# A change to a kernel

A Trainium2 kernel in raw Bass. Each change is traced through the code before it is run; then its result is given, and at the end why.

## The inputs

From the reference program:

~~~python
D_MODEL = 1024
BATCH = 1
SEQ = 2048
DEPTH = 2
BLOCK = 128
MLA_HEADS = 6
MLA_Q_RANK = 192
MLA_KV_RANK = 128
MLA_NOPE = 64
MLA_ROPE = 32
MLA_V = 64
DIFF_HEADS = 4
DIFF_QK = 32
DIFF_V = 64
SWA_HEADS = 6
SWA_KV_HEADS = 2
SWA_DIM = 64
WINDOW = 128
W_MLA = MLA_HEADS * MLA_V
W_DIFF = DIFF_HEADS * DIFF_V
W_SWA = SWA_HEADS * SWA_DIM
D_MIX = W_MLA + W_DIFF + W_SWA
IN_SIZES = (MLA_Q_RANK, MLA_KV_RANK, MLA_ROPE,
            DIFF_HEADS * 2 * DIFF_QK, DIFF_HEADS * 2 * DIFF_QK, W_DIFF,
            W_SWA, SWA_KV_HEADS * SWA_DIM, SWA_KV_HEADS * SWA_DIM,
            D_MIX)
D_IN = sum(IN_SIZES)
REL_BUCKETS = 32
REL_MAX_DIST = 128
BIAS_HEADS = DIFF_HEADS + SWA_HEADS
ROPE_THETA = 10000.0
DEEPNORM_ALPHA = (2 * DEPTH) ** 0.25
DEEPNORM_BETA = (8 * DEPTH) ** -0.25
kernel_name = "hymba_style_mla_diff_swa_encoder"
_drawn_inputs = setup_inputs
def setup_inputs(seed: int = 0) -> dict:
    key = jax.random.key(seed)
    ks = jax.random.split(key, 14)
    f32 = jnp.float32
    nrm = lambda k, shape, sc: jax.random.normal(k, shape, f32) * sc
    return {
        "x": nrm(ks[0], (BATCH, SEQ, D_MODEL), 1.0),
        "w_in": nrm(ks[1], (DEPTH, D_MODEL, D_IN), D_MODEL ** -0.5),
        "mla_q_norm": 1.0 + nrm(ks[2], (DEPTH, MLA_Q_RANK), 0.02),
        "mla_kv_norm": 1.0 + nrm(ks[3], (DEPTH, MLA_KV_RANK), 0.02),
        "mla_w_uq": nrm(ks[4], (DEPTH, MLA_Q_RANK, MLA_HEADS * (MLA_NOPE + MLA_ROPE)), MLA_Q_RANK ** -0.5),
        "mla_w_ukv": nrm(ks[5], (DEPTH, MLA_KV_RANK, MLA_HEADS * (MLA_NOPE + MLA_V)), MLA_KV_RANK ** -0.5),
        "diff_lambda": nrm(ks[6], (DEPTH, 4, DIFF_QK), 0.1),
        "diff_subln": 1.0 + nrm(ks[7], (DEPTH, DIFF_V), 0.02),
        "swa_sink": nrm(ks[8], (DEPTH, SWA_HEADS), 0.5),
        "rel_bias": nrm(ks[9], (REL_BUCKETS, BIAS_HEADS), 0.3),
        "w_out": nrm(ks[10], (DEPTH, D_MIX, D_MODEL), DEEPNORM_BETA * D_MIX ** -0.5),
        "ln_g": 1.0 + nrm(ks[11], (DEPTH, D_MODEL), 0.02),
        "ln_b": nrm(ks[12], (DEPTH, D_MODEL), 0.02),
    }
def setup_inputs(seed=0):
    import zlib
    import numpy as np
    out = dict(_drawn_inputs(seed))
    spreads = {}
    factors = {'mla_q_norm': 8.0,
     'mla_kv_norm': 8.0,
     'mla_w_uq': 3.834,
     'mla_w_ukv': 3.647,
     'diff_lambda': 8.0,
     'diff_subln': 8.0,
     'swa_sink': 64.0,
     'rel_bias': 4.791}
    for name, (base, spread) in spreads.items():
        noise = np.random.default_rng([zlib.crc32(name.encode()), seed]).standard_normal(out[name].shape)
        drawn = base * np.exp(spread * noise) if base else spread * noise
        out[name] = __import__('jax').numpy.asarray(drawn.astype(out[name].dtype))
    for name, factor in factors.items():
        out[name] = (out[name] * factor).astype(out[name].dtype)
    return out
~~~

## The kernel

This version passes the check below. Parts that the changes do not touch are left out, as marked.

~~~python
import math
from contextlib import ExitStack
import numpy as np
import concourse.bass as bass
from concourse import mybir
ALU = mybir.AluOpType
ACT = mybir.ActivationFunctionType
F32 = mybir.dt.float32
F32R = mybir.dt.float32r
AX = mybir.AxisListType
ds = bass.ds
DEPTH = 2
SEQ = 2048
D = 1024
P = 128
KD = D // P
NB = SEQ // P
CH = 512
NCH = SEQ // CH
MLA_HEADS, Q_RANK, KV_RANK, NOPE, ROPE, DV = 6, 192, 128, 64, 32, 64
DIFF_HEADS, DIFF_QK = 4, 32
SWA_HEADS, SWA_KV, SWA_DIM, WINDOW = 6, 2, 64, 128
GRP = SWA_HEADS // SWA_KV
D_MIX = (MLA_HEADS + DIFF_HEADS + SWA_HEADS) * DV
REL_BUCKETS, REL_MAX_DIST = 32, 128
BIAS_HEADS = DIFF_HEADS + SWA_HEADS
ALPHA = float((2 * DEPTH) ** 0.25)
MLA_SCALE = 1.0 / math.sqrt(NOPE + ROPE)
# ... lines 29 to 32 left out
N_RAW, N_SPLIT = 14, 8
N_TILES = N_RAW + N_SPLIT
V_HEADS = MLA_HEADS + DIFF_HEADS + SWA_KV
REL_W = 4 * P - 1
def lam_init(layer):
    return 0.8 - 0.6 * math.exp(-0.3 * layer)
def build(nc, x, w_in, q_norm, kv_norm, w_uq, w_uk, w_uv, lam_vecs, subln, sink, rel_bias,
          w_out, ln_g, ln_b, c_ident, c_rope, c_onehot, c_window, c_sides, c_blocks, c_rows,
          c_pairs, out):
    dram = lambda name, shape: nc.dram_tensor(name, shape, F32).ap()
    skew_d = dram("skew_d", (BIAS_HEADS, P * REL_W))
    band_d = dram("band_d", (BIAS_HEADS, 2, P, 3 * P))
    band_f_d = dram("band_f_d", (SWA_HEADS, P, 3 * P))
    side_d = dram("side_d", (DIFF_HEADS, 32, SEQ))
    block_d = dram("block_d", (32, SEQ))
    raw_d = dram("raw_d", (N_RAW, P, SEQ))
    split_d = dram("split_d", (2, N_SPLIT * P, SEQ))
    mq_d = dram("mq_d", (MLA_HEADS, 2, NOPE + ROPE, SEQ))
    mk_d = dram("mk_d", (MLA_HEADS, 2, NOPE, SEQ))
    kr_d = dram("kr_d", (2, ROPE, SEQ))
    v_d = dram("v_d", (V_HEADS, P, NB, DV))
    o_d = dram("o_d", (D_MIX, SEQ))
    x1_d = dram("x1_d", (SEQ, D))
    with ExitStack() as top:
        ident = top.enter_context(nc.sbuf_tensor("ident", [P, P], F32))
        ident_r = top.enter_context(nc.sbuf_tensor("ident_r", [P, P], F32R))
        ones = top.enter_context(nc.sbuf_tensor("ones", [P, P], F32))
        psum = top.enter_context(nc.psum_tensor("psum", [P, 8, 512], F32))
        shared = (nc, top, ident, ident_r, ones, psum)
        bias_tables(shared, rel_bias, c_ident, c_onehot, c_window, c_sides, c_blocks, c_rows,
                    skew_d, band_d, band_f_d, side_d, block_d)
        for layer in range(DEPTH):
            src = x if layer == 0 else x1_d
            dst = out if layer == DEPTH - 1 else x1_d
# ... lines 67 to 74 stand in the diff
            output_projection(shared, layer, src, raw_d, o_d, subln, w_out, ln_g, ln_b, c_pairs, dst)
def stage(shared, name):
    nc = shared[0]
    ctx = ExitStack()
    used = []
    def sem(n):
        used.append(nc.alloc_semaphore(f"{name}_{n}"))
        return used[-1]
    def clear():
        nc.clear_and_free_semaphores(used)
        nc.all_engine_barrier()
    ctx.callback(clear)
    sb = lambda n, shape, dt=F32: ctx.enter_context(nc.sbuf_tensor(f"{name}_{n}", shape, dt))
    two = lambda n: [sem(f"{n}{b}") for b in range(2)]
    return ctx, sb, sem, two
def bias_tables(shared, rel_bias, c_ident, c_onehot, c_window, c_sides, c_blocks, c_rows,
                skew_d, band_d, band_f_d, side_d, block_d):
    nc, top, ident, ident_r, ones, psum = shared
    ctx, sb, sem, two = stage(shared, "tab")
    with ctx:
        onehot = sb("onehot", [REL_BUCKETS, REL_W])
        table = sb("table", [REL_BUCKETS, BIAS_HEADS])
        spread = sb("spread", [REL_BUCKETS, BIAS_HEADS, P])
        by_rel = sb("by_rel", [P, BIAS_HEADS, REL_W])
        tiles = sb("tiles", [P, BIAS_HEADS, 3 * P])
        tiles_hi = sb("tiles_hi", [P, BIAS_HEADS, 3 * P], F32R)
        tiles_lo = sb("tiles_lo", [P, BIAS_HEADS, 3 * P], F32R)
        window = sb("window", [P, 3 * P])
        sides = sb("sides", [32, 2, SEQ])
        rows = sb("rows", [32, 2])
        far = sb("far", [32, 2, BIAS_HEADS])
        acc = sb("acc", [32, SEQ])
        acc_hi = sb("acc_hi", [32, SEQ], F32R)
        side = sb("side", [32, DIFF_HEADS, SEQ], F32R)
        blocks = sb("blocks", [32, SEQ])
        blocks_r = sb("blocks_r", [32, SEQ], F32R)
        loaded, spread_ready, rel_psum, rel_ready, skewed, toeplitz = (
            sem(n) for n in ("loaded", "spread_ready", "rel_psum", "rel_ready", "skewed", "toeplitz"))
        masked, tiles_ready, side_ready, stored, chain, ones_set = (
            sem(n) for n in ("masked", "tiles_ready", "side_ready", "stored", "chain", "ones_set"))
        scales = [1.0 / DIFF_SCALE] * DIFF_HEADS + [1.0 / SWA_SCALE] * SWA_HEADS
        with nc.Block() as block:
            @block.sync
            def _(sp):
                for dst, src in ((ident[:, :], c_ident), (onehot[:, :], c_onehot), (table[:, :], rel_bias),
                                 (window[:, :], c_window), (sides[:, :, :], c_sides),
                                 (blocks[:, :], c_blocks), (rows[:, :], c_rows)):
                    sp.dma_start(dst, src).then_inc(loaded, 16)
                for n, bucket in enumerate((REL_BUCKETS // 2 - 1, REL_BUCKETS - 1)):
# ... lines 124 to 136 left out
                sp.dma_start(band_d[:, 0].rearrange("h p n -> p h n"), tiles_hi[:, :, :].bitcast(F32)
                             ).then_inc(stored, 16)
                sp.dma_start(band_d[:, 1].rearrange("h p n -> p h n"), tiles_lo[:, :, :].bitcast(F32)
                             ).then_inc(stored, 16)
                sp.wait_ge(side_ready, DIFF_HEADS + 1)
                sp.dma_start(side_d.rearrange("h r n -> r h n"), side[:, :, :].bitcast(F32)).then_inc(stored, 16)
                sp.dma_start(block_d, blocks_r[:, :].bitcast(F32)).then_inc(stored, 16)
                sp.wait_ge(stored, 80)
            @block.gpsimd
            def _(pool):
                nc.gpsimd.memset(ones[:, :], 1.0).then_inc(ones_set, 1)
            @block.tensor
            def _(pe):
                pe.wait_ge(spread_ready, 1)
                for h in range(BIAS_HEADS):
                    if h >= 8:
                        pe.wait_ge(rel_ready, h - 7)
                    nc.tensor.matmul(psum[:, h % 8, 0:REL_W], spread[:, h, :], onehot[:, :],
                                     start=True, stop=True).then_inc(rel_psum, 1)
            @block.scalar
            def _(act):
                for h in range(BIAS_HEADS):
                    act.wait_ge(rel_psum, h + 1)
                    nc.scalar.activation(by_rel[:, h, :], psum[:, h % 8, 0:REL_W], ACT.Copy,
                                         scale=scales[h]).then_inc(rel_ready, 1)
            @block.vector
            def _(dve):
                dve.wait_ge(loaded, 16 * 9)
                dve.wait_ge(ones_set, 1)
                for h in range(BIAS_HEADS):
                    last = nc.vector.tensor_scalar(spread[:, h, :], ones[0:REL_BUCKETS, :], table[:, h:h + 1],
                                                   None, ALU.mult)
                last.then_inc(spread_ready, 1)
                nc.vector.tensor_copy(ident_r[:, :], ident[:, :])
                nc.vector.tensor_copy(blocks_r[:, :], blocks[:, :]).then_inc(side_ready, 1)
                n = 0
                for h in range(DIFF_HEADS):
# ... lines 174 to 176 left out
                    nc.vector.scalar_tensor_tensor(acc[:, :], sides[:, 1, :], far[:, 1, h:h + 1], acc[:, :],
                                                   ALU.mult, ALU.add).then_inc(chain, 1)
                    dve.wait_ge(chain, n + 2)
                    nc.vector.tensor_copy(acc_hi[:, :], acc[:, :]).then_inc(chain, 1)
                    dve.wait_ge(chain, n + 3)
                    nc.vector.tensor_scalar(acc[:, :], acc[:, :], rows[:, 0:1], None, ALU.mult).then_inc(chain, 1)
                    dve.wait_ge(chain, n + 4)
                    nc.vector.scalar_tensor_tensor(side[:, h, :], acc_hi[:, :], rows[:, 1:2], acc[:, :],
                                                   ALU.mult, ALU.add).then_inc(side_ready, 1)
# ... lines 186 to 188 left out
                for h in range(DIFF_HEADS, BIAS_HEADS):
                    last = nc.vector.tensor_tensor(tiles[:, h, :], tiles[:, h, :], window[:, :], ALU.add)
                last.then_inc(masked, 1)
# ... lines 192 to 196 left out
def input_projection(shared, layer, x, w_in, raw_d, split_d):
    nc, top, ident, ident_r, ones, psum = shared
    ctx, sb, sem, two = stage(shared, f"in{layer}")
    with ctx:
# ... lines 201 to 210 left out
        hi_stored, lo_stored = sem("hi_stored"), sem("lo_stored")
        x_turned, x_hi_ready, x_lo_ready = sem("x_turned"), sem("x_hi_ready"), sem("x_lo_ready")
        w_hi_ready, w_lo_ready, h_psum = sem("w_hi_ready"), sem("w_lo_ready"), sem("h_psum")
        act_out, dve_out = sem("act_out"), sem("dve_out")
        w_tiles = w_in[layer]
        half = SEQ // 2
# ... lines 217 to 221 left out
        with nc.Block() as block:
            @block.sync
            def _(sp):
# ... lines 225 to 270 left out
            def _(pool):
                pool.sem_inc(h_psum, 2)
                with pool.Fori(0, N_TILES // 2) as i:
                    for b in range(2):
                        pool.wait_ge(w_loaded[b], i * 16 + 16)
                        pool.wait_ge(h_psum, i * 2 + (b + 1))
                        nc.gpsimd.tensor_tensor(w_hi[:, b], w_raw[:, b], ones[:, :].unsqueeze(1).broadcast_to(
                            [P, KD, P]), ALU.mult).then_inc(w_hi_ready, 1)
                        pool.wait_ge(w_hi_ready, i * 2 + (b + 1))
                        nc.gpsimd.tensor_tensor(w_lo[:, b], w_raw[:, b], w_hi[:, b], ALU.subtract
                                                ).then_inc(w_lo_ready, 1)
# ... lines 282 to 364 left out
def latent_projection(shared, layer, raw_d, q_norm, kv_norm, w_uq, w_uk, w_uv, c_rope,
                      mq_d, mk_d, kr_d, v_d):
    nc, top, ident, ident_r, ones, psum = shared
    ctx, sb, sem, two = stage(shared, f"lat{layer}")
    QW = MLA_HEADS * (NOPE + 2 * ROPE)
    RANK_B = Q_RANK - P
# ... lines 371 to 374 left out
    JOBS = [("kr", None, slice(2 * ROPE, 3 * ROPE))] + [("nope", t, slice(0, P)) for t in range(3)]
    JOBS += [("rot", None, slice(0, P)), ("rot", None, slice(0, 2 * ROPE))] + [("key", 6 + t, slice(0, P)) for t in range(3)]
    DVE_OPS = ["kr_a", "kr_b", "lo0", "lo1", "lo2", "lo3", "a0", "b0", "a1", "b1", "lo4", "lo5", "lo6", "lo7", "lo8"]
    after = {name: n + 1 for n, name in enumerate(DVE_OPS)}
    freed = ["lo1", "lo2", "lo3", "a0", "b0", "b1", "lo6", "lo7", "lo8"]
    with ctx:
# ... lines 381 to 428 left out
        with nc.Block() as block:
# ... lines 430 to 464 left out
            def _(pool):
# ... lines 466 to 492 left out
            def _(pe):
                def turn_values(t):
                    pe.wait_ge(vt_loaded, 16 * (t + 1))
                    for q in range(4):
# ... lines 497 to 499 left out
                        for b in range(4):
                            last = nc.tensor.transpose(psum[:, n % 2, b * P:(b + 1) * P],
                                                       vt[:, (4 * q + b) * P:(4 * q + b + 1) * P], ident[:, :])
                        last.then_inc(v_psum, 1)
                turn_values(0)
                pe.wait_ge(sq_ready, 2)
                for b in range(NB):
                    at = slice(b * P, (b + 1) * P)
                    nc.tensor.matmul(psum[:, 2, b:b + 1], squares[:, 0, at], ones[:, 0:1], start=True, stop=False)
                    last = nc.tensor.matmul(psum[:, 2, b:b + 1], squares[0:RANK_B, 1, at], ones[0:RANK_B, 0:1],
                                            start=False, stop=True)
                last.then_inc(sums, 1)
                pe.wait_ge(sq_ready, 3)
                for b in range(NB):
                    last = nc.tensor.matmul(psum[:, 3, b:b + 1], squares[:, 0, b * P:(b + 1) * P], ones[:, 0:1],
                                            start=True, stop=True)
                last.then_inc(sums, 1)
                turn_values(1)
                turn_values(2)
                for n in range(2 * NB // 4):
# ... lines 520 to 522 left out
                    last = nc.tensor.matmul(psum[:, 4 + n % 4, :], ones[:, :],
                                            diag[:, n % 2].rearrange("p a n -> p (a n)"), start=True, stop=True)
                    last.then_inc(spread, 1)
                for t, (col, kind) in enumerate(TILES):
# ... lines 527 to 529 left out
                    if kind == "q":
                        pe.wait_ge(wq_ready, 4)
                        w_h, w_l, blocks = wq_hi, wq_lo, ((0, 0, P), (1, 1, RANK_B))
                    else:
                        pe.wait_ge(wk_ready, 2)
                        w_h, w_l, blocks = wk_hi, wk_lo, ((2, 0, P),)
# ... lines 536 to 540 left out
                    for n, (w, x_, (b, wb, rows)) in enumerate(terms):
                        for k in range(NCH):
                            last = nc.tensor.matmul(psum[:, 4 * (t % 2) + k, :], w[0:rows, wb, col:col + P],
                                                    x_[0:rows, b, k * CH:(k + 1) * CH],
                                                    start=(n == 0), stop=(n == len(terms) - 1))
                    last.then_inc(proj, 1)
                for b in range(NB):
                    pe.wait_ge(dve_done, after["lo7"]) if b < 4 else pe.wait_ge(v_out, 4 * N_VT + b - 3)
                    at = slice(b * P, (b + 1) * P)
                    for n, (x_, w) in enumerate(((hi, wk_hi), (lo, wk_hi), (hi, wk_lo))):
                        last = nc.tensor.matmul(psum[:, 4 + b % 4, 0:MLA_HEADS * DV], x_[:, 2, at], w[:, 1, :],
                                                start=(n == 0), stop=(n == 2))
                    last.then_inc(v_psum, 1)
            @block.scalar
            def _(act):
                def copy_values(t):
                    if t >= 1:
                        act.wait_ge(v_stored, 16 * t)
                    for q in range(4):
                        n = 4 * t + q
                        act.wait_ge(v_psum, n + 1)
                        nc.scalar.activation(v_turned[:, :, 4 * q:4 * q + 4, :], psum[:, n % 2, :].rearrange(
                            "p (b h d) -> p h b d", b=4, d=DV), ACT.Copy).then_inc(v_out, 1)
# ... lines 564 to 571 left out
                for n in range(3):
                    act.wait_ge(normed, n + 1)
                    nc.scalar.activation(hi[c_rows[n], n, :], c[c_rows[n], n, :], ACT.Copy).then_inc(hi_ready, 1)
                rot_n = 0
                for j, (kind, tile, rows) in enumerate(JOBS):
                    if j >= 2:
                        act.wait_ge(out_stored[j % 2], stored_after[j - 1][j % 2])
                    if tile is None:
                        rot_n += 1
                        act.wait_ge(rotated, rot_n)
                        src = (rot_a if rot_n != 3 else rot2_a)[rows]
                    else:
                        act.wait_ge(proj, tile + 1)
                        src = flat(tile, rows)
                    nc.scalar.activation(out_hi[rows, j % 2, :], src, ACT.Copy).then_inc(act_hi, 1)
                for b in range(NB):
                    n = 4 * N_VT + b
                    act.wait_ge(v_psum, n + 1)
                    nc.scalar.activation(v_mla[:, :, b, :], psum[:, 4 + b % 4, 0:MLA_HEADS * DV].rearrange(
                        "p (h d) -> p h d", d=DV), ACT.Copy).then_inc(v_out, 1)
            @block.vector
            def _(dve):
                for n, (rank, over) in enumerate(NORMS):
                    dve.wait_ge(sums, n + 1)
                    nc.vector.tensor_scalar(means[:, n * NB:(n + 1) * NB], psum[:, 2 + n, 0:NB], over, 1e-6,
                                            ALU.mult, ALU.add).then_inc(means_ready, 1)
                dve.wait_ge(inv_ready, 1)
                def diags(first):
                    for n in range(first, first + NB):
                        if n >= 8 and n % 4 == 0:
                            dve.wait_ge(spread, n // 4 - 1)
                        nc.vector.tensor_scalar(diag[:, n // 4 % 2, n % 4, :], ident[:, :], inv[:, n:n + 1], None,
                                                ALU.mult).then_inc(diag_ready, 1)
                def apply(n):
                    nc.vector.scalar_tensor_tensor(c[c_rows[n], n, :], psum[c_rows[n], 4:8, :].rearrange(
                        "p a n -> p (a n)"), gains[c_rows[n], n:n + 1], c[c_rows[n], n, :], ALU.mult, ALU.mult
# ... lines 608 to 610 left out
                    nc.vector.tensor_tensor(lo[c_rows[n], n, :], c[c_rows[n], n, :], hi[c_rows[n], n, :],
                                            ALU.subtract).then_inc(lo_ready, 1)
                diags(0)
                dve.wait_ge(spread, NB // 4)
                apply(0)
                apply(1)
                diags(NB)
                split(0)
                split(1)
                dve.wait_ge(spread, 2 * NB // 4)
                apply(2)
                kr = JOBS[0][2]
                partner = slice(kr.stop, kr.stop + ROPE)
                nc.vector.tensor_tensor(rot_a[kr], c[kr, 1, :], cos[kr, :], ALU.mult).then_inc(dve_done, 1)
                nc.vector.tensor_tensor(rot_b[kr], c[partner, 1, :], sin[partner, :], ALU.mult).then_inc(dve_done, 1)
                split(2)
                def job_lo(j):
                    kind, tile, rows = JOBS[j]
                    dve.wait_ge(act_hi, j + 1)
                    src = flat(tile, rows) if tile is not None else (rot2_a if j == 5 else rot_a)[rows]
                    nc.vector.tensor_tensor(out_lo[rows, j % 2, :], src, out_hi[rows, j % 2, :], ALU.subtract
                                            ).then_inc(dve_done, 1)
                for j in range(4):
                    job_lo(j)
                dve.wait_ge(proj, R1 + 1)
                nc.vector.tensor_tensor(rot_a[:, :], flat(R1), cos[:, :], ALU.mult).then_inc(dve_done, 1)
                dve.wait_ge(proj, S1 + 1)
                nc.vector.tensor_tensor(rot_b[:, :], flat(S1), sin[:, :], ALU.mult).then_inc(dve_done, 1)
                dve.wait_ge(proj, RS2 + 1)
                low, high = JOBS[5][2], slice(2 * ROPE, P)
                dve.wait_ge(v_stored, 16 * N_VT)
                nc.vector.tensor_tensor(rot2_a[low], flat(RS2, low), cos[low, :], ALU.mult).then_inc(dve_done, 1)
# ... lines 643 to 648 stand in the diff
    ctx, sb, sem, two = stage(shared, f"{kind}{layer}")
    mla = kind == "mla"
    M = 1 if mla else 2
    HEADS = MLA_HEADS if mla else DIFF_HEADS
    K = NOPE + ROPE if mla else P
    OPS = 2
    SLOTS = 2 if mla else 3
    TURN0, N_TURN = 2 * SLOTS, 6 // SLOTS - 1
    PV0, N_PV = TURN0 + N_TURN, 8 - TURN0 - N_TURN
    DEEP = 2 if mla else 4
    SCALE = MLA_SCALE if mla else DIFF_SCALE
    V0 = 0 if mla else MLA_HEADS
    STEPS = 2 * NB
    GROUPS = STEPS // 2
    PAIRS = HEADS // 2
    HALF = SEQ // 2
    HALVES = 2 * M * STEPS
    CHUNKS = 4 // N_TURN
    DRAIN = 4
    with ctx:
        q_op = sb("q_op", [K, 2, OPS, SEQ], F32R)
        k_op = sb("k_op", [K, 2, OPS, SEQ], F32R)
        v_op = sb("v_op", [P, 2, NB, DV])
        probs = sb("probs", [P, DEEP, SEQ])
        turned = sb("turned", [P, 2, NB, 2 * P])
        o_head = sb("o_head", [DV, 2, SEQ])
        odd = sb("odd", [DV, 2, 2 * P])
        total = sb("total", [DV, 2, 2 * P])
        diag = sb("diag", [P, 2, 2, P])
        row_max = sb("row_max", [P, 2, M, 2])
        shift = sb("shift", [P, 2, M])
        row_sum = sb("row_sum", [P, 2, M, 2])
        sums = sb("sums", [P, 2, 4])
        loaded, v_loaded, o_stored = two("loaded"), two("v_loaded"), two("o_stored")
        scored, maxed, shifted, exped, summed, inverted, diag_ready = (
            sem(n) for n in ("scored", "maxed", "shifted", "exped", "summed", "inverted", "diag_ready"))
        turn_done, copied, pv_done, odd_out, total_out, o_ready = (
            two("turn_done"), two("copied"), sem("pv_done"), sem("odd_out"), sem("total_out"), sem("o_ready"))
        if not mla:
# ... lines 688 to 692 left out
            lam_loaded, lam_chain, dots_ready, dots_exp, ratio_ready, mixed = (
                sem(n) for n in ("lam_loaded", "lam_chain", "dots_ready", "dots_exp", "ratio_ready", "mixed"))
        LOADS = 16 * (6 if mla else 18)
        def slot_of(n, m, half):
            at = 2 * (M * (n % STEPS) + m) + half
# ... lines 698 to 700 left out
        def banks(n, m, half):
            slot, _ = slot_of(n, m, half)
            return psum[:, 2 * slot:2 * slot + 2, :]
        def exp_target(n, m):
            return probs[:, n % DEEP, :] if m == 0 else probs1[:, n % 2, :]
        def done_by(first, n, lag):
            return n - lag < STEPS and (n >= lag or not first)
        def group_at(first, n, lag):
            return (n - lag) // 2 if (n - lag) % 2 == 0 and done_by(first, n, lag) else None
        with nc.Block() as block:
            @block.sync
            def _(sp):
                def load(head, b):
                    one = lambda ap: ap.rearrange("o r n -> (o r) n")
                    inc = lambda dst, src: sp.dma_start(dst.bitcast(F32), src).then_inc(loaded[b], 16)
                    if mla:
                        for part in range(2):
                            inc(q_op[:, b, part, :], one(mq_d[ds(head, 1), part]))
                            inc(k_op[0:NOPE, b, part, :], one(mk_d[ds(head, 1), part]))
                            inc(k_op[NOPE:K, b, part, :], kr_d[part])
                    else:
                        for m in range(2):
                            for r, (pq, pk) in enumerate(((0, 0), (1, 0), (0, 1))):
                                at = slice(r * DIFF_QK, (r + 1) * DIFF_QK)
                                row = head * (2 * DIFF_QK) + m * DIFF_QK
                                inc(q_op[at, b, m, :], split_d[pq, ds(row, DIFF_QK), :])
                                inc(k_op[at, b, m, :], split_d[pk, ds(row + (T_DK - T_DQ) * P, DIFF_QK), :])
                            inc(q_op[3 * DIFF_QK:P, b, m, :], one(side_d[ds(head, 1)]))
                            inc(k_op[3 * DIFF_QK:P, b, m, :], block_d)
                        for part in range(2):
                            inc(band[:, b, part, :], one(band_d[ds(head, 1), part]))
                    sp.dma_start(v_op[:, b].rearrange("p b d -> p (b d)"),
                                 v_d[ds(head + V0, 1)].rearrange("o p b d -> (o p) (b d)")).then_inc(v_loaded[b], 16)
                def store(head, b):
                    sp.wait_ge(o_ready, (head + 1) * (NB // 2) + N_PV)
                    row = head * DV + V0 * DV
                    sp.dma_start(o_d[ds(row, DV), :], o_head[:, b, :]).then_inc(o_stored[b], 16)
                if not mla:
                    sp.dma_start(vecs[:, :, :], lam_vecs[layer:layer + 1].rearrange("o a n -> o (a n)")
                                 .partition_broadcast(P)).then_inc(lam_loaded, 16)
                for b in range(2):
                    load(b, b)
                with sp.Fori(0, PAIRS - 1) as i:
                    for b in range(2):
                        store(i * 2 + b, b)
                        load(i * 2 + (b + 2), b)
                for b in range(2):
                    store(HEADS - 2 + b, b)
                for b in range(2):
                    sp.wait_ge(o_stored[b], 16 * (PAIRS + 1))
# ... lines 751 to 755 left out
            def _(pe):
                def scores(i, n, m, half):
                    b, qb = n // NB, n % NB
                    at = slice(qb * P, (qb + 1) * P)
                    slot, free = slot_of(n, m, half)
                    if qb == 0 and m == 0 and half == 0:
                        pe.wait_ge(loaded[b], i * LOADS + LOADS)
                    pe.wait_ge(exped, i * HALVES + (free + SLOTS))
                    if mla:
                        terms = [(q_op[:, b, x_, at], y_) for x_, y_ in ((0, 0), (0, 1), (1, 0))]
                    else:
                        terms = [(q_op[:, b, m, at], m)]
                    pieces = [] if mla else band_pieces(qb)
                    ops = [(c, q, k_op[:, b, y_, c * CH:(c + 1) * CH], slice(0, CH)) for q, y_ in terms
                           for c in (2 * half, 2 * half + 1)]
                    ops += [(a // CH, ident_r[:, :], band[:, b, part, off:off + z - a], slice(a % CH, a % CH + z - a))
                            for part in range(2) for a, z, off in pieces if a // CH // 2 == half]
                    for n_, (c, q, k_, cols) in enumerate(ops):
                        first = all(o[0] != c for o in ops[:n_])
                        final = all(o[0] != c for o in ops[n_ + 1:])
                        last = nc.tensor.matmul(psum[:, 2 * slot + c % 2, cols], q, k_, start=first, stop=final)
                    last.then_inc(scored, 1)
                def turns(i, n, c):
                    if mla:
                        pe.wait_ge(exped, i * HALVES + (2 * n + c // 2 + 1 + SLOTS))
                    else:
                        pe.wait_ge(mixed, i * (2 * STEPS) + (2 * n + c // 2 + 1))
                    pe.wait_ge(copied[c % N_TURN], i * (CHUNKS * STEPS) + (CHUNKS * n + c // N_TURN + 1))
                    for k in range(4):
                        kb = 4 * c + k
                        last = nc.tensor.transpose(psum[:, TURN0 + c % N_TURN, k * P:(k + 1) * P],
                                                   probs[:, n % DEEP, kb * P:(kb + 1) * P], ident[:, :])
                    last.then_inc(turn_done[c % N_TURN], 1)
                def pv(i, g, chunk):
                    b = g // (NB // 2) % 2
                    bank = PV0 + g % N_PV
                    if chunk == 0:
                        if g % (NB // 2) == 0:
                            pe.wait_ge(v_loaded[b], i * 16 + 16)
# ... lines 795 to 797 left out
                    for kb in range(4 * chunk, 4 * chunk + 4):
                        e = kb % 2
                        last = nc.tensor.matmul(psum[e * DV:(e + 1) * DV, bank, 0:2 * P], v_op[:, b, kb, :],
                                                turned[:, g % 2, kb, :], start=(kb < 2), stop=(kb >= NB - 2))
                    if chunk == 3:
                        pe.wait_ge(diag_ready, i * STEPS + (2 * g + 2))
                        last = nc.tensor.matmul(psum[0:DV, bank, 2 * P:4 * P], ones[:, 0:DV],
# ... lines 805 to 822 left out
                def turn_of_diff(i, n, first):
                    early, late = group_at(first, n, 3), group_at(first, n, 4)
                    for m in range(M):
                        old = n - 2 + m
# ... lines 827 to 903 left out
                def maximum(i, n, m, half):
                    s = M * n + m
                    dve.wait_ge(scored, i * HALVES + (2 * s + half + 1))
                    nc.vector.tensor_reduce(row_max[:, n % 2, m, half:half + 1], banks(n, m, half), AX.XY, ALU.max
                                            ).then_inc(maxed, 1)
# ... lines 909 to 1001 left out
    nc, top, ident, ident_r, ones, psum = shared
    ctx, sb, sem, two = stage(shared, f"win{layer}")
    SQ0, SK0 = (T_SQ - T_DQ) * P, (T_SK - T_DQ) * P
    O0 = (MLA_HEADS + DIFF_HEADS) * DV
    RING, TURN0, PV = 5, 5, 7
    LOADS = 16 * 6
    H = SWA_HEADS
# ... lines 1009 to 1011 left out
        k_lo = sb("k_lo", [P, SWA_KV, SEQ], F32R)
        v_op = sb("v_op", [P, SWA_KV, NB, DV])
# ... lines 1014 to 1016 left out
        probs = sb("probs", [P, 2, H, 3 * P])
# ... lines 1018 to 1026 left out
        consts, zeroed, negated, scored, topped, exped, gapped, sink_exped = (
            sem(n) for n in ("consts", "zeroed", "negated", "scored", "topped", "exped", "gapped", "sink_exped"))
        denoms, inverted, scaled, turn_done, copied, pv_done, o_ready, o_stored = (
            sem(n) for n in ("denoms", "inverted", "scaled", "turn_done", "copied", "pv_done", "o_ready", "o_stored"))
# ... lines 1031 to 1033 left out
        for qb in range(NB):
# ... lines 1035 to 1068 left out
            def _(pool):
                nc.gpsimd.memset(k_lo[SWA_DIM:P, :, :].bitcast(F32), 0.0).then_inc(zeroed, 1)
            @block.tensor
            def _(pe):
                def scores(qb, h):
                    u, (a, z) = H * qb + h, window(qb)
                    w = (z - a) * P
                    keys, at = slice(a * P, z * P), slice(qb * P, (qb + 1) * P)
                    if h == 0 and (qb == 0 or (z - 1) * P % CH == 0):
                        pe.wait_ge(loaded[(z - 1) * P // CH], LOADS)
                    if u >= RING:
                        pe.wait_ge(exped, u - RING + 1)
                    dst = psum[:, u % RING, 0:w]
                    nc.tensor.matmul(dst, q_op[:, h, at], k_op[:, h // GRP, keys], start=True, stop=False)
                    nc.tensor.matmul(dst, q_op[:, h, at], k_lo[:, h // GRP, keys], start=False, stop=True
                                     ).then_inc(scored, 1)
# ... lines 1085 to 1201 left out
def output_projection(shared, layer, x, raw_d, o_d, subln, w_out, ln_g, ln_b, c_pairs, dst):
    nc, top, ident, ident_r, ones, psum = shared
    ctx, sb, sem, two = stage(shared, f"out{layer}")
    CO = 2 * P
# ... lines 1206 to 1209 left out
    MS, RT = 6, 7
# ... lines 1211 to 1256 left out
                def store(n):
                    sp.wait_ge(shifted, n + 1)
                    sp.dma_start(dst[n * P:(n + 1) * P, :], res[:, n % 2, :]).then_inc(y_stored[n % 2], 16)
# ... lines 1260 to 1336 left out
            def _(act):
                def squares(c):
                    act.wait_ge(o_loaded[c % 2], 16 * (c // 2 + 1))
                    if c >= 2:
                        act.wait_ge(sq_psum, c - 1)
                    nc.scalar.activation(sq[:, c % 2], o_in[:, c % 2, B0:B1, :], ACT.Square).then_inc(sq_ready, 1)
                def high(c):
                    act.wait_ge(gated, c + 1)
                    if c >= 2:
                        act.wait_ge(y_psum, TB * (c - 1))
                    nc.scalar.activation(z_hi[:, c % 2], o_in[:, c % 2], ACT.Copy).then_inc(z_hi_ready, 1)
                squares(0)
                for k in range(KD):
                    act.wait_ge(w_loaded[k % RAW], 16 * (k // RAW + 1))
                    nc.scalar.activation(w_hi[:, k, :], w_raw[:, k % RAW, :], ACT.Copy).then_inc(w_hi_ready, 1)
                    if k == 3:
                        high(0)
                squares(1)
                for c in range(1, NCO):
                    high(c)
                    if c + 1 < NCO:
                        squares(c + 1)
            @block.gpsimd
            def _(pool):
                nc.gpsimd.memset(half_neg[:, :], -0.5).then_inc(const_ready, 1)
                pool.wait_ge(consts, 64)
                pool.wait_ge(const_ready, 1)
                def rms(c):
                    pool.wait_ge(mean_ready, c + 1)
                    if c >= 2:
                        pool.wait_ge(spread_ready, c - 1)
                    nc.gpsimd.tensor_tensor(rms_inv[:, c % 2, :], mean_sq[:, c % 2, :], half_neg[:, :], ALU.pow
                                            ).then_inc(rms_ready, 1)
                rms(0)
                for n in range(NB):
                    e = n % 2
                    if n % TB == 0 and n // TB + 1 < NCO:
                        rms(n // TB + 1)
                    pool.wait_ge(moments_ready, 2 * (n + 1))
                    nc.gpsimd.tensor_tensor(rstd[:, e:e + 1], moments[:, e, 1:2], half_neg[:, 0:1], ALU.pow
                                            ).then_inc(rstd_ready, 1)
                    pool.wait_ge(centred, n + 1)
                    nc.gpsimd.tensor_tensor(res[:, e, :], res[:, e, :], g_row[:, :], ALU.mult).then_inc(scaled, 1)
                    pool.wait_ge(scaled, n + 1)
                    nc.gpsimd.tensor_tensor(res[:, e, :], res[:, e, :], b_row[:, :], ALU.add).then_inc(shifted, 1)
# ... lines 1382 to 1462 left out
    half = REL_BUCKETS // 2
# ... lines 1464 to 1478 left out
    kb, qb = np.arange(NB)[:, None], np.arange(SEQ)[None, :] // P
# ... lines 1480 to 1534 left out
~~~

## The check

Each version is built for the chip and then run in the instruction-level simulator with its race detector on. The run must end, and the outputs must be finite and agree with the reference within bounds. A version can fail by a data race, a semaphore race, a deadlock, NaN or inf, wrong values, a read of memory that it has not written, or a refusal by the build. The simulator fills memory that was never written with NaN and refuses most reads of bytes that still belong to an earlier tile.

## Change 1, to the kernel above

~~~diff
--- before.py
+++ after.py
@@ -67,8 +67,7 @@
             input_projection(shared, layer, src, w_in, raw_d, split_d)
             latent_projection(shared, layer, raw_d, q_norm, kv_norm, w_uq, w_uk, w_uv, c_rope,
                               mq_d, mk_d, kr_d, v_d)
-            full_attention(shared, layer, "mla", lam_vecs, mq_d, mk_d, kr_d, split_d, v_d,
-                           band_d, side_d, block_d, o_d)
+            latent_attention(shared, layer, mq_d, mk_d, kr_d, v_d, o_d)
             full_attention(shared, layer, "diff", lam_vecs, mq_d, mk_d, kr_d, split_d, v_d,
                            band_d, side_d, block_d, o_d)
             window_attention(shared, layer, sink, split_d, v_d, band_f_d, o_d)
@@ -643,6 +642,260 @@
                 nc.vector.tensor_tensor(rot2_b[low], flat(RS2, high), sin[high, :], ALU.mult).then_inc(dve_done, 1)
                 for j in range(4, len(JOBS)):
                     job_lo(j)
+def latent_attention(shared, layer, mq_d, mk_d, kr_d, v_d, o_d):
+    nc, top, ident, ident_r, ones, psum = shared
+    ctx, sb, sem, two = stage(shared, f"mla{layer}")
+    K, H = NOPE + ROPE, MLA_HEADS
+    HALF = SEQ // 2
+    UNITS, STEPS = 2 * H, 2 * H * NB
+    QB = HALF // P
+    LEAD, LAG, RING = 4, 2, 6
+    S0, A0, PV, AUX = 0, 4, 6, 7
+    Z_AT, M_AT = 5, NB - LEAD + 1
+    DRAIN = Z_AT + 1
+    on_pool = [kb for kb in range(NB) if kb % 3 != 2]
+    on_dve = [kb for kb in range(NB) if kb % 3 == 2]
+    with ctx:
+        q_hi = sb("q_hi", [P, 2, SEQ], F32R)
+        q_lo = sb("q_lo", [K, 2, SEQ], F32R)
+        k_hi = sb("k_hi", [P, 2, SEQ], F32R)
+        k_lo = sb("k_lo", [K, 2, SEQ], F32R)
+        v_op = sb("v_op", [P, 2, NB, DV])
+        probs = sb("probs", [P, RING, HALF])
+        sum_pool = sb("sum_pool", [P, 2, HALF])
+        sum_dve = sb("sum_dve", [P, 2, HALF])
+        o_raw = sb("o_raw", [P, 2, CH])
+        o_out = sb("o_out", [P, 2, CH])
+        row_max = sb("row_max", [P, 2, QB, 2])
+        neg_max = sb("neg_max", [P, 2, QB])
+        m_rows = sb("m_rows", [QB, 2, P], F32R)
+        a_loaded, s_loaded, v_loaded, m_loaded = two("a_loaded"), two("s_loaded"), two("v_loaded"), two("m_loaded")
+        ones_set, swept, maxed, negated, m_turned, m_copied = (
+            sem(n) for n in ("ones_set", "swept", "maxed", "negated", "m_turned", "m_copied"))
+        scored, exped, pool_added, dve_added, pv_done, pv_copied, z_psum, o_ready = (
+            sem(n) for n in ("scored", "exped", "pool_added", "dve_added", "pv_done", "pv_copied", "z_psum", "o_ready"))
+        inverted, o_stored = sem("inverted"), two("o_stored")
+        def added_with(blocks, per_unit, s):
+            return s // NB * per_unit + max(blocks.index(s % NB), 1)
+        def sweep_banks(g):
+            return A0 if g >= NB else (A0, S0, S0 + 2)[g % 3]
+        with nc.Block() as block:
+            @block.sync
+            def _(sp):
+                def load(h):
+                    b = h % 2
+                    inc = lambda dst, src, s: sp.dma_start(dst.bitcast(F32), src).then_inc(s[b], 16)
+                    inc(q_hi[0:K, b, :], mq_d[h, 0], a_loaded)
+                    inc(k_hi[0:NOPE, b, :], mk_d[h, 0], a_loaded)
+                    inc(k_hi[NOPE:K, b, :], kr_d[0], a_loaded)
+                    inc(q_lo[:, b, :], mq_d[h, 1], s_loaded)
+                    inc(k_lo[0:NOPE, b, :], mk_d[h, 1], s_loaded)
+                    inc(k_lo[NOPE:K, b, :], kr_d[1], s_loaded)
+                    sp.dma_start(v_op[:, b].rearrange("p b d -> p (b d)"), v_d[h].rearrange("p b d -> p (b d)")
+                                 ).then_inc(v_loaded[b], 16)
+                def store(u):
+                    h, c = u // 2, u % 2
+                    sp.wait_ge(o_ready, u + 1)
+                    dst = o_d[h * DV:(h + 1) * DV, c * HALF:(c + 1) * HALF].rearrange("d (a n) -> a d n", n=CH)
+                    for a in range(2):
+                        sp.dma_start(dst[a], o_out[a * DV:(a + 1) * DV, u % 2, :]).then_inc(o_stored[u % 2], 16)
+                load(0)
+                load(1)
+                for u in range(UNITS):
+                    store(u)
+                    if u % 2 == 1 and u // 2 + 2 < H:
+                        sp.wait_ge(pv_done, (u + 1) * NB)
+                        load(u // 2 + 2)
+                for b in range(2):
+                    sp.wait_ge(o_stored[b], 16 * UNITS)
+            @block.tensor
+            def _(pe):
+                def sweep(g):
+                    u, qb, half = g // NB, g % NB // 2, g % 2
+                    h, c = u // 2, u % 2
+                    b = h % 2
+                    if g % (2 * NB) == 0:
+                        pe.wait_ge(a_loaded[b], 48 * (h // 2 + 1))
+                    if g >= NB:
+                        pe.wait_ge(maxed, g)
+                    elif g >= 3:
+                        pe.wait_ge(maxed, g - 2)
+                    at = slice(c * HALF + qb * P, c * HALF + (qb + 1) * P)
+                    for n in range(2):
+                        keys = slice(half * HALF + n * CH, half * HALF + (n + 1) * CH)
+                        last = nc.tensor.matmul(psum[:, sweep_banks(g) + n, :], q_hi[0:K, b, at], k_hi[0:K, b, keys],
+                                                start=True, stop=True)
+                    last.then_inc(swept, 1)
+                def turn_max(u):
+                    pe.wait_ge(negated, u + 1)
+                    if u >= 2:
+                        pe.wait_ge(inverted, u - 1)
+                    nc.tensor.transpose(psum[0:QB, AUX, 0:P], neg_max[:, u % 2, :], ident[:, :]).then_inc(m_turned, 1)
+                def scores(s):
+                    u, kb = s // NB, s % NB
+                    h, c = u // 2, u % 2
+                    b = h % 2
+                    if kb == 0:
+                        pe.wait_ge(m_loaded[u % 2], 16 * (u // 2 + 1))
+                        if c == 0:
+                            pe.wait_ge(s_loaded[b], 48 * (h // 2 + 1))
+                        if s == 0:
+                            pe.wait_ge(ones_set, 1)
+                            pe.wait_ge(maxed, NB)
+                    if s >= 2:
+                        pe.wait_ge(exped, s - 1)
+                    keys = slice(kb * P, (kb + 1) * P)
+                    for m, (k_, q_, rows) in enumerate(((k_hi, q_hi, K + 1), (k_hi, q_lo, K), (k_lo, q_hi, K))):
+                        for a in range(2):
+                            at = slice(c * HALF + a * CH, c * HALF + (a + 1) * CH)
+                            last = nc.tensor.matmul(psum[:, S0 + 2 * (s % 2) + a, :], k_[0:rows, b, keys],
+                                                    q_[0:rows, b, at], start=(m == 0), stop=(m == 2))
+                    last.then_inc(scored, 1)
+                def product(s):
+                    u, kb = s // NB, s % NB
+                    b = u // 2 % 2
+                    if kb == 0:
+                        pe.wait_ge(v_loaded[b], 16 * (u // 4 + 1))
+                        if u >= 1:
+                            pe.wait_ge(pv_copied, u)
+                    pe.wait_ge(exped, s + 1)
+                    for a in range(2):
+                        last = nc.tensor.matmul(psum[a * DV:(a + 1) * DV, PV, :], v_op[:, b, kb, :],
+                                                probs[:, s % RING, a * CH:(a + 1) * CH],
+                                                start=(kb == 0), stop=(kb == NB - 1))
+                    last.then_inc(pv_done, 1)
+                def total(u):
+                    pe.wait_ge(dve_added, (u + 1) * len(on_dve))
+                    if u + 1 < UNITS:
+                        pe.wait_ge(m_copied, u + 2)
+                    for a in range(2):
+                        last = nc.tensor.matmul(psum[a * DV:(a + 1) * DV, AUX, :], ones[:, 0:DV],
+                                                sum_dve[:, u % 2, a * CH:(a + 1) * CH], start=True, stop=True)
+                    last.then_inc(z_psum, 1)
+                for g in range(NB):
+                    sweep(g)
+                turn_max(0)
+                for g in range(NB, NB + LEAD):
+                    sweep(g)
+                for s in range(STEPS + DRAIN):
+                    u, kb = s // NB, s % NB
+                    if s < STEPS:
+                        scores(s)
+                        if kb == M_AT and u + 1 < UNITS:
+                            turn_max(u + 1)
+                        if s + NB + LEAD < STEPS:
+                            sweep(s + NB + LEAD)
+                    if LAG <= s < STEPS + LAG:
+                        product(s - LAG)
+                    if kb == Z_AT and u >= 1:
+                        total(u - 1)
+            @block.scalar
+            def _(act):
+                def shift(u):
+                    act.wait_ge(m_turned, u + 1)
+                    nc.scalar.activation(m_rows[:, u % 2, :], psum[0:QB, AUX, 0:P], ACT.Copy).then_inc(m_copied, 1)
+                    act.wait_ge(m_copied, u + 1)
+                    h, c = u // 2, u % 2
+                    act.dma_start(q_hi[K:K + 1, h % 2, c * HALF:(c + 1) * HALF].bitcast(F32),
+                                  m_rows[:, u % 2, :].bitcast(F32)).then_inc(m_loaded[u % 2], 16)
+                def raw_out(u):
+                    act.wait_ge(pv_done, NB * (u + 1))
+                    if u >= 2:
+                        act.wait_ge(o_ready, u - 1)
+                    nc.scalar.activation(o_raw[:, u % 2, :], psum[:, PV, :], ACT.Copy).then_inc(pv_copied, 1)
+                shift(0)
+                for s in range(STEPS + LAG + 1):
+                    u, kb = s // NB, s % NB
+                    if kb == LAG and u >= 1:
+                        raw_out(u - 1)
+                    if s < STEPS:
+                        act.wait_ge(scored, s + 1)
+                        if s >= RING:
+                            old = s - RING
+                            act.wait_ge(pv_done, old + 1)
+                            if old % NB in on_pool:
+                                act.wait_ge(pool_added, added_with(on_pool, len(on_pool) - 1, old))
+                            else:
+                                act.wait_ge(dve_added, added_with(on_dve, len(on_dve), old))
+                        nc.scalar.activation(probs[:, s % RING, :].rearrange("p (a n) -> p a n", n=CH),
+                                             psum[:, S0 + 2 * (s % 2):S0 + 2 * (s % 2) + 2, :], ACT.Exp, scale=MLA_SCALE
+                                             ).then_inc(exped, 1)
+                    if kb == M_AT and u + 1 < UNITS:
+                        shift(u + 1)
+            @block.gpsimd
+            def _(pool):
+                for b in range(2):
+                    last = nc.gpsimd.memset(k_hi[K:K + 1, b, :].bitcast(F32), 1.0)
+                last.then_inc(ones_set, 1)
+                done = 0
+                for u in range(UNITS):
+                    acc = sum_pool[:, u % 2, :]
+                    if u >= 2:
+                        pool.wait_ge(dve_added, (u - 1) * len(on_dve))
+                    for n, kb in enumerate(on_pool[1:]):
+                        s = u * NB + kb
+                        pool.wait_ge(exped, s + 1)
+                        first = probs[:, (u * NB + on_pool[0]) % RING, :] if n == 0 else acc
+                        if n:
+                            pool.wait_ge(pool_added, done)
+                        nc.gpsimd.tensor_tensor(acc, first, probs[:, s % RING, :], ALU.add).then_inc(pool_added, 1)
+                        done += 1
+            @block.vector
+            def _(dve):
+                def maximum(g):
+                    u, qb, half = g // NB, g % NB // 2, g % 2
+                    dve.wait_ge(swept, g + 1)
+                    bank = sweep_banks(g)
+                    nc.vector.tensor_reduce(row_max[:, u % 2, qb, half:half + 1], psum[:, bank:bank + 2, :], AX.XY,
+                                            ALU.max).then_inc(maxed, 1)
+                def negate(u):
+                    dve.wait_ge(maxed, NB * (u + 1))
+                    if u >= 2:
+                        dve.wait_ge(m_turned, u - 1)
+                    nc.vector.tensor_reduce(neg_max[:, u % 2, :], row_max[:, u % 2, :, :], AX.X, ALU.max, negate=True
+                                            ).then_inc(negated, 1)
+                def add(s):
+                    u, kb = s // NB, s % NB
+                    acc, n = sum_dve[:, u % 2, :], on_dve.index(kb)
+                    dve.wait_ge(exped, s + 1)
+                    if n == 1 and u >= 2:
+                        dve.wait_ge(z_psum, u - 1)
+                    if n >= 2:
+                        dve.wait_ge(dve_added, u * len(on_dve) + n - 1)
+                    if n >= 1:
+                        first = probs[:, (u * NB + on_dve[0]) % RING, :] if n == 1 else acc
+                        nc.vector.tensor_tensor(acc, first, probs[:, s % RING, :], ALU.add).then_inc(dve_added, 1)
+                def join(u):
+                    dve.wait_ge(pool_added, (u + 1) * (len(on_pool) - 1))
+                    dve.wait_ge(dve_added, (u + 1) * len(on_dve) - 1)
+                    nc.vector.tensor_tensor(sum_dve[:, u % 2, :], sum_dve[:, u % 2, :], sum_pool[:, u % 2, :], ALU.add
+                                            ).then_inc(dve_added, 1)
+                def divide(u):
+                    dve.wait_ge(z_psum, u + 1)
+                    dve.wait_ge(pv_copied, u + 1)
+                    if u >= 2:
+                        dve.wait_ge(o_stored[u % 2], 32 * (u // 2))
+                    nc.vector.reciprocal(o_out[:, u % 2, :], psum[:, AUX, :]).then_inc(inverted, 1)
+                    dve.wait_ge(inverted, u + 1)
+                    nc.vector.tensor_tensor(o_out[:, u % 2, :], o_raw[:, u % 2, :], o_out[:, u % 2, :], ALU.mult
+                                            ).then_inc(o_ready, 1)
+                for g in range(NB):
+                    maximum(g)
+                negate(0)
+                for g in range(NB, NB + LEAD):
+                    maximum(g)
+                for s in range(STEPS + DRAIN + 2):
+                    u, kb = s // NB, s % NB
+                    if s < STEPS and kb == M_AT and u + 1 < UNITS:
+                        negate(u + 1)
+                    if s + NB + LEAD < STEPS:
+                        maximum(s + NB + LEAD)
+                    if 1 <= s <= STEPS and (s - 1) % NB in on_dve:
+                        add(s - 1)
+                    if kb == 2 and u >= 1:
+                        join(u - 1)
+                    if kb == Z_AT + 1 and u >= 1:
+                        divide(u - 1)
 def full_attention(shared, layer, kind, lam_vecs, mq_d, mk_d, kr_d, split_d, v_d, band_d, side_d,
                    block_d, o_d):
     nc, top, ident, ident_r, ones, psum = shared
~~~

### Trace

1. The hunks, in order.
 - Hunk 1 replaces the "mla" call of `full_attention` with `latent_attention(... mq_d, mk_d, kr_d, v_d, o_d)`.
 - Hunk 2 adds that function. Its SBUF buffers are `q_hi/q_lo/k_hi/k_lo`, `v_op`, `probs` (ring of 6), `sum_pool`, `sum_dve`, `o_raw`, `o_out`, `row_max`, `neg_max` and `m_rows`.
 - PSUM banks are 0-3 for scores, 4-5 for the sweep, 6 for PV and 7 for AUX. The first sweep also uses 0-3.
 - Semaphores are five pairs (`a_loaded`, `s_loaded`, `v_loaded`, `m_loaded`, `o_stored`) and fifteen singles. All five engines have programs.

2. Space per partition: four operands at 16 KiB make 64, `v_op` 8, `probs` 24, the two sums 16, `o_raw` and `o_out` 8, the rest about 1.2. The total is near 121 KiB, well below 208.

3. Sweep banks. `(A0, S0, S0+2)[g % 3]` gives g=0:4, 1:0, 2:2, 3:4. g=3 waits `maxed, 1`, so max(0) has read bank 4. g=15 uses bank 4 and waits 13, which covers g=12. g=16 onward uses bank 4 with `wait_ge(maxed, g)`, so the previous maximum is finished. `scores(0)` waits `maxed, NB`, which frees banks 0-3. Later `scores(s)` waits `exped, s - 1`, meaning exp(s-2), the last reader of its pair.

4. Does `row_max` lose a value? At DVE step 16u+12, maximum(16u+32) begins unit u+2, in the slot of unit u. `negate(u)` ran at step 16(u-1)+13, and PE waited `negated` in `turn_max(u)` before issuing that sweep. `negate(u+1)` at 16u+13 needs `maxed` 16u+32, while 16u+33 maxima have already been issued. `neg_max` reuse waits `m_turned, u - 1`, the transpose of u-2. Nothing is lost.

5. AUX has three users.
 - `turn_max(1)` at s=13 has no `inverted` wait. Its earlier reader is shift(0), and PE passed `m_loaded[0]` at `scores(0)`, whose DMA followed `m_copied`.
 - `turn_max(u)` for u>=2 waits `inverted, u - 1`, the reciprocal of unit u-2.
 - `total(u)` waits `m_copied, u + 2`, so shift(u+1) has read the bank.
 - The last, `total(11)`, has no such wait, and must follow divide(10)'s read. It waits `dve_added, 60`, whose last increment is join(11) at DVE step 194. divide(10) is at DVE step 182 and had waited on its own `inverted`. It is ordered.

6. The shift row. ACT waits `m_turned`, writes `m_rows[:, u % 2]`, waits `m_copied`, then issues the DMA into `q_hi[K:K+1, ...]`. Row order is block by block, which matches query 128*qb+p. Reuse of `m_rows` by u+2 waits for `m_turned`, which PE issued after waiting `m_loaded` for u. The destination half was last read by unit u-4, whose products ACT has waited for. `load` writes `q_hi[0:K]` only, so it misses row 96. `k_hi` row 96 comes from the Pool memset, and `ones_set` is waited before `scores(0)`. The source is [8,128] and the destination [1,1024]: the element counts match, the shapes do not. Whether the builder wants equal shapes is not in the printed lines. The Trainium skill's DMA page has each side walk its own pattern, the partition coming from dim 0, and both patterns keep to that.

7. Probability ring. `on_pool` is 0,1,3,4,6,7,9,10,12,13,15, giving 10 adds. `on_dve` is 2,5,8,11,14, giving 4 adds plus join, so 5. At s=6 ACT needs old=0: `max(0,1)` = 1, the Pool add that reads blocks 0 and 1. At s=8 old=2 needs `dve_added` 1, which is add(5), the reader of slots 2 and 5. Middle: s=22, old=16 gives 10+1=11, unit 1's first Pool add. Every overwrite also waits `pv_done, old + 1`. The slots are safe.

8. Accumulators. Pool waits `pool_added, done` between dependent adds, which the skill's GPSIMD page asks for across cores. DVE adds wait 5u+n-1, and join waits 5u+4 and 10(u+1). Reuse of `sum_pool[u % 2]` waits `(u-1)*5`, which is join(u-2). Reuse of `sum_dve` waits `z_psum, u - 1`, which is total(u-2). Both counts fit.

9. PV and output. product(16u) waits `pv_copied, u`. raw_out(u-1) at ACT step 16u+2 waits `pv_done` 16u, whose product PE issues at step 16u+1. `o_raw` reuse waits `o_ready, u - 1`, and `o_out` reuse waits 32*(u//2), both stores of u-2. The final wait, 16*12=192, equals six units of two DMAs. The two matmuls write partitions 0-63 and 64-127, different quadrants, so each `start` clears only its own bits.

10. Loads. `load(h+2)` waits `pv_done` for the whole of head h, after which no PE read of that buffer remains; PE matmuls complete in order. Thresholds 48*(h//2+1) and 16*(u//4+1) are full totals. The sweep that first needs head h+2 is at s=32h+44. `store(2h+1)` precedes the load and needs divide at DVE step 32h+38, so no cycle forms.

11. Possible deadlock around a unit's end. PE step 16u+13 runs scores, then `turn_max(u+1)`, which needs negate(u+1) at the start of DVE step 16u+13. DVE step 16u+12 ends with add(16u+11), needing exped 16u+12, already issuable. ACT's shift comes after exp(16u+13), whose scores precede the transpose. At 16u+5 `total(u-1)` needs join at DVE step 16u+2, which needs Pool's kb=15 add and so exped 16u. Tail: the PE loop reaches 197, ACT 194, DVE 199, covering total(11), raw_out(11) and divide(11) at 198. All finish.

12. Values. The transposed scores are hi·hi + lo_q·hi + hi·lo_k minus the row maximum, each query's shift appearing equally in numerator and denominator, so rounding to F32R cancels. The maximum omits only the small split terms, so the exponent stays near or below 0 and the denominator near 1 or more. Output rows `h*DV` match the old `row`. GpSimd touches only SBUF, and `reciprocal` takes one PSUM input.

13. Forecast: a pass. The riskiest ordered access is `total(11)` over AUX, closed by `pe.wait_ge(dve_added, (u + 1) * len(on_dve))`. The remaining doubt is the build's view of the differently shaped row DMA.

Verdict before the run: it passes the check (chance of passing: 82 in 100).

### Result

The version passed the check.

## Why change 1 passed

A near version failed with a data race:

~~~text
RaceCondition: Single-core race (core 0)
WRITE(mla0_probs) without proper synchronization with prior op READ(mla0_probs) which is Pool instruction #74, but this WRITE is only synchronized with Pool instructions through #73.
Prior Instruction I-5833 :  PL TensorTensor wait:S[mla0_exped]>=2 out=[dt.float32@mla0_sum_pool_set:[[2048, 128], [1, 1024]]] in=[dt.float32@mla0_probs_set:[[6144, 128], [1, 1024]], dt.float32@mla0_probs_set+1024:[[6144, 128], [1, 1024]]] op=AluOpType.add  update:S[mla0_pool_added]++1
[cut]
~~~

From that version to this one:

~~~diff
--- before.py
+++ after.py
@@ -676,7 +676,6 @@
             sem(n) for n in ("scored", "exped", "pool_added", "dve_added", "pv_done", "pv_copied", "z_psum", "o_ready"))
         inverted, o_stored = sem("inverted"), two("o_stored")
-        def adds_before(blocks, s):
-            u, kb = s // NB, s % NB
-            return u * (len(blocks) - 1) + max(sum(b < kb for b in blocks) - 1, 0)
+        def added_with(blocks, per_unit, s):
+            return s // NB * per_unit + max(blocks.index(s % NB), 1)
         def sweep_banks(g):
             return A0 if g >= NB else (A0, S0, S0 + 2)[g % 3]
@@ -813,7 +812,10 @@
                         act.wait_ge(scored, s + 1)
                         if s >= RING:
-                            act.wait_ge(pv_done, s - RING + 1)
-                            act.wait_ge(pool_added, adds_before(on_pool, s - RING + 1))
-                            act.wait_ge(dve_added, adds_before(on_dve, s - RING + 1) + (s - RING + 1) // NB)
+                            old = s - RING
+                            act.wait_ge(pv_done, old + 1)
+                            if old % NB in on_pool:
+                                act.wait_ge(pool_added, added_with(on_pool, len(on_pool) - 1, old))
+                            else:
+                                act.wait_ge(dve_added, added_with(on_dve, len(on_dve), old))
                         nc.scalar.activation(probs[:, s % RING, :].rearrange("p (a n) -> p a n", n=CH),
                                              psum[:, S0 + 2 * (s % 2):S0 + 2 * (s % 2) + 2, :], ACT.Exp, scale=MLA_SCALE
~~~

The easiest place to break is reuse of the six-slot `probs` ring. The first Pool add of a unit reads two blocks: `first = probs[:, (u * NB + on_pool[0]) % RING, :] if n == 0 else acc`, together with block 1. Block 0 therefore stays in use until add 1 completes. When `old` is 0, `added_with` gives 0 * 10 + max(0, 1) = 1, so exp(6) waits for that add. When `old` is 16 it gives 11. On DVE, block 2 is read by add(5), and `old` = 2 gives 1.

The near version called `adds_before(on_pool, s - RING + 1)`. At s = 6 that is `adds_before(on_pool, 1)`: one block lies below 1, less 1 is 0, so the wait asks for nothing. `pv_done` orders only the PE read.

The message names the Pool add with `wait:S[mla0_exped]>=2`, reading `mla0_probs` at offsets 0 and 1024. That is unit 0's first add, instruction #74, while the write was ordered only through #73. The writer's own line is cut, so exp(6) is likely. The same formula gives 0 for DVE block 2, a second gap that is not run.

The deciding rule comes from the code and the message: the overwrite must wait for the count reached by the add that reads the slot.

The trace in hindsight. The forecast was right. Step 7 decided it: it computed `max(0,1)` = 1 at s = 6, `dve_added` 1 at s = 8 and 11 at s = 22, which is where the near version fell short. The result settles for the build and simulator the doubt in steps 6 and 13 about the row DMA from [8,128] to [1,1024]. Step 6 noted that the builder's view of it was not printed. Step 13 called `total(11)` over AUX the riskiest ordered access; its wait on count 60 does close it, though the near failure lay in the ring. The pass settles nothing about the chip.

To carry over. When a slot ring has readers that combine two blocks in their first operation, compute the overwrite's wait for the first block of each reader's list, since that block is released by the add that also reads the second.
